# A change to a kernel

A Trainium2 kernel in raw Bass. Each change is traced through the code before it is run; then its result is given, and at the end why.

## The inputs

From the reference program:

~~~python
D_MODEL = 1024
BATCH = 1
SEQ = 256
DEPTH = 2
MLA_HEADS = 16
MLA_NOPE_DIM = 64
MLA_ROPE_DIM = 32
MLA_QK_DIM = MLA_NOPE_DIM + MLA_ROPE_DIM
MLA_V_DIM = 64
MLA_Q_RANK = 768
MLA_KV_RANK = 256
ROPE_THETA = 10000.0
Q_BLOCK = 128
LRU_WIDTH = 1024
LRU_BLOCKS = 4
LRU_BLOCK_W = LRU_WIDTH // LRU_BLOCKS
CONV_WIDTH = 4
LRU_C = 8.0
SWA_HEADS = 16
SWA_KV_HEADS = 2
SWA_GROUP = SWA_HEADS // SWA_KV_HEADS
SWA_HEAD_DIM = 64
WINDOW = 128
N_BRANCH = 3
D_FF = 4 * D_MODEL
EPS = 1e-6
IN_SIZES = (MLA_Q_RANK, MLA_KV_RANK, MLA_ROPE_DIM, LRU_WIDTH, LRU_WIDTH,
            SWA_HEADS * SWA_HEAD_DIM, SWA_KV_HEADS * SWA_HEAD_DIM, SWA_KV_HEADS * SWA_HEAD_DIM,
            N_BRANCH * D_MODEL)
D_IN = sum(IN_SIZES)
kernel_name = "hybrid_mla_rglru_swa_gated_block"
~~~

The reference program's inputs, by name, type and shape:

~~~text
x: float32 [1, 256, 1024]
norm1: float32 [2, 1024]
w_in: float32 [2, 1024, 7456]
mla_q_a_norm: float32 [2, 768]
mla_kv_a_norm: float32 [2, 256]
w_uq: float32 [2, 768, 1536]
w_ukv: float32 [2, 256, 2048]
mla_q_norm: float32 [2, 96]
mla_k_norm: float32 [2, 96]
conv_w: float32 [2, 4, 1024]
conv_b: float32 [2, 1024]
w_rg_a: float32 [2, 4, 256, 256]
b_rg_a: float32 [2, 1024]
w_rg_x: float32 [2, 4, 256, 256]
b_rg_x: float32 [2, 1024]
lru_lambda: float32 [2, 1024]
swa_q_norm: float32 [2, 64]
swa_k_norm: float32 [2, 64]
swa_sinks: float32 [2, 16]
w_branch: float32 [2, 3, 1024, 1024]
w_out: float32 [2, 1024, 1024]
norm2: float32 [2, 1024]
w_ff1: float32 [2, 1024, 4096]
w_ff2: float32 [2, 4096, 1024]
~~~

## The kernel

This version passes the check below. Parts that the changes do not touch are left out, as marked.

~~~python
from contextlib import ExitStack
import concourse.bass as bass
from concourse import mybir
F32 = mybir.dt.float32
F32R = mybir.dt.float32r
ACT = mybir.ActivationFunctionType
ALU = mybir.AluOpType
AX = mybir.AxisListType
P = 128
DEPTH = 2
D = 1024
SEQ = 256
DC = D // P
HEADS = 16
NOPE, ROPE = 64, 32
QRANK, KVRANK = 768, 256
EPS = 1e-6
NEG = -1e30
RING = 3
UNIT = 16 * P
U_CQ, U_CKV, U_KK, U_LX, U_SQ, U_SV, U_RA, U_RX, U_LG = 0, 3, 4, 5, 9, 13, 14, 15, 16
U_UQ, U_UK, U_UV, U_GB, U_BB, U_GC, U_GA, U_BC, U_BA = 20, 28, 29, 30, 34, 38, 42, 46, 50
U_OUT, U_FF, UNITS = 54, 58, 90
UQ_COLS, SV_COLS = 12 * P, 8 * P
T_CQ, T_CKV, T_KK, T_LX, T_SQ, T_SV, T_RA, T_RX, T_LG = 0, 3, 4, 5, 9, 13, 14, 18, 22
T_UQ, T_UK, T_UV, T_GB, T_BB, T_GC, T_GA, T_BC, T_BA = 26, 34, 38, 42, 46, 50, 54, 58, 62
T_OUT, FILLS = 66, 70
E_N1, E_CQ, E_KK, E_N2, MEANS = 0, 1, 2, 3, 4
M_SQ, M_UQ, M_UK, SUMS = 0, 4, 12, 16
C_SQ, C_UQ, C_UK, TOK = 0, 32, 160, 192
SPREAD = (("q", 0), ("q", 1), ("q", 2), ("q", 3), ("k", 0), ("q", 4), ("k", 1), ("q", 5), ("k", 2),
          ("q", 6), ("k", 3), ("q", 7))
SPREAD_AT = -3
FF_J = 16
PARAM_SIZES = (("g1", 8), ("cqg", 6), ("ckvg", 2), ("qge", 1), ("qgo", 1), ("kng", 1), ("krg", 1),
               ("sqg", 1), ("skg", 1), ("cw0", 8), ("cw1", 8), ("cw2", 8), ("cw3", 8), ("cb", 8),
               ("bra", 8), ("brx", 8), ("lam", 8), ("g2", 8), ("sink", 16))
PCOL, NPAR = {}, 0
for _name, _n in PARAM_SIZES:
    PCOL[_name] = NPAR
    NPAR += _n
DVE_CHAIN = 136
ACT_CHAIN = 4
class Signal:
    def __init__(self, sem, per_layer, credit=0):
        self.sem, self.per, self.credit = sem, per_layer, credit
    def at(self, layer, n):
        return layer * self.per + (self.credit + n)
def trunk(nc, x_in, stream, params, cs_tab, mats, masks, out):
    with ExitStack() as ctx:
        def sb(name, shape, dt=F32):
            return ctx.enter_context(nc.sbuf_tensor(name, shape, dt))
        def sig(name, per, credit=0):
            return Signal(ctx.enter_context(nc.semaphore(name)), per, credit)
# ... lines 55 to 57 left out
        xT = sb("xT", [P, DC, SEQ])
        H_hi, H_lo = sb("H_hi", [P, DC, SEQ], F32R), sb("H_lo", [P, DC, SEQ], F32R)
        Y_hi, Y_lo = sb("Y_hi", [P, DC, SEQ], F32R), sb("Y_lo", [P, DC, SEQ], F32R)
        Z_hi, Z_lo = sb("Z_hi", [P, DC, SEQ], F32R), sb("Z_lo", [P, DC, SEQ], F32R)
        QA = sb("QA", [P, HEADS, SEQ])
        XR = sb("XR", [P, DC, SEQ + 4])
        AB = sb("AB", [P, HEADS, SEQ])
        XC = sb("XC", [P, DC, SEQ])
        SQ = sb("SQ", [P, DC, SEQ])
        KK = sb("KK", [P, 2, SEQ])
        SV = sb("SV", [P, 2, P])
        sq_t = sb("sq_t", [P, 2, 512])
        sd = sb("sd", [P, 2, 512])
        shift = sb("shift", [P, SEQ])
        S = sb("S", [P, 2, 2, 384])
        PT = sb("PT", [P, 2, 2, 384])
# ... lines 74 to 76 left out
        csg = sb("csg", [P, 2, SEQ])
        mat = sb("mat", [P, 8, P])
        mask = sb("mask", [P, 5 * P])
        zero = sb("zero", [P, P], F32R)
        eps = sb("eps", [P, 1])
        hb = sb("hb", [P, 2, DC])
        mark = sb("mark", [P, 4])
        ls = sb("ls", [P, 2, DC])
        spt = sb("spt", [P, 5, DC])
        nm = sb("nm", [P, 2, 4])
        se = sb("se", [P, 2, 4])
        tok = sb("tok", [P, TOK])
        rs = sb("rs", [P, 2, 4])
        V = XC[:, :, :].rearrange("p c t -> p (c t)").rearrange("p (k n) -> p k n", k=2)
        M1024, IDENT, M768, M256, MEVEN, MODD, M64, M32 = range(8)
        def pc(name, i=0, n=1):
            return pl[:, PCOL[name] + i:PCOL[name] + i + n]
        acc = ctx.enter_context(nc.psum_tensor("acc", [P, 3, 512], F32))
        big = ctx.enter_context(nc.psum_tensor("big", [P, 4, 512], F32))
        po = ctx.enter_context(nc.psum_tensor("po", [P, 512], F32))
# ... lines 97 to 99 left out
        unit_used = sig("unit_used", UNITS, RING)
# ... lines 101 to 103 left out
        par_in, mat_in, tab_in = sig("par_in", 0), sig("mat_in", 0), sig("tab_in", 0)
        mean_in = sig("mean_in", 0)
        setup = sig("setup", 0)
        lam_exp = sig("lam_exp", 2)
        x_ready = sig("x_ready", 4, 4)
        x_squared = sig("x_squared", 8)
        summed = sig("summed", SUMS)
        tok_root = sig("tok_root", 4)
        tok_inv = sig("tok_inv", 3)
        fanned = sig("fanned", len(SPREAD))
        spread = sig("spread", len(SPREAD))
        scaled = sig("scaled", len(SPREAD))
        mean_done = sig("mean_done", MEANS)
        root_done = sig("root_done", MEANS)
        normed = sig("normed", MEANS, 2)
        xn_ready = sig("xn_ready", 8)
        lat_ready = sig("lat_ready", 4)
        h_hi, h_lo = sig("h_hi", 8), sig("h_lo", 8)
        lat_hi, lat_lo = sig("lat_hi", 4), sig("lat_lo", 4)
        conv_ready = sig("conv_ready", 4)
        xc_hi, xc_lo = sig("xc_hi", 4), sig("xc_lo", 4)
        rope_in = sig("rope_in", 9)
# ... lines 126 to 162 left out
        def filled(l, t):
            s, n = ends[t]
            return s.sem, s.at(l, n)
        def read_out(l, t):
            s = evacuated[t % 2]
            return s.sem, s.at(l, t // 2 + 1)
        block = ctx.enter_context(nc.Block())
        @block.sync
        def _(sp_):
            sp_.dma_start(mat[:, M1024, :], mats[:, M1024, :]).then_inc(mean_in.sem, 16)
            for half in range(2):
                c = slice(4 * half, 4 * half + 4)
                sp_.dma_start(xT[:, c, :], x_in[:, c, :]).then_inc(x_in_sem[half].sem, 16)
                if half == 0:
                    sp_.dma_start(raw[:, 0, :], stream[0, :, :]).then_inc(raw_in[0].sem, 16)
            sp_.dma_start(par[:, :, :], params).then_inc(par_in.sem, 16)
            sp_.dma_start(raw[:, 1, :], stream[1, :, :]).then_inc(raw_in[1].sem, 16)
            sp_.dma_start(raw[:, 2, :], stream[2, :, :]).then_inc(raw_in[2].sem, 16)
            sp_.dma_start(mat[:, M1024 + 1:, :], mats[:, M1024 + 1:, :]).then_inc(mat_in.sem, 16)
            sp_.dma_start(cs[:, :, :], cs_tab).then_inc(tab_in.sem, 16)
            sp_.dma_start(mask[:, :], masks).then_inc(tab_in.sem, 16)
# ... lines 184 to 188 left out
            sp_.wait_ge(x_ready.sem, x_ready.at(DEPTH - 1, 4))
            sp_.dma_start(out, xT[:, :, :]).then_inc(out_done.sem, 16)
            sp_.wait_ge(out_done.sem, 16)
        @block.scalar
        def _(act):
            sc = nc.scalar
            def split_hi(l, u, cols=UNIT, it=0, slot=None):
                s = u % RING if slot is None else slot
                act.wait_ge(raw_in[s].sem, l * raw_in[s].per + it * 32 + 16 * (u // RING + 1))
                act.wait_ge(unit_used.sem, l * UNITS + it * 6 + (u + 1))
                sc.activation(whi[:, s, 0:cols], raw[:, s, 0:cols], ACT.Copy).then_inc(hi_ready.sem, 1)
            def bank(t):
                return acc[:, t % 2, :]
            def two(ap):
                return ap.rearrange("p c t -> p (c t)")
            def evac_copy(l, t, dst, func=ACT.Copy, **kw):
                act.wait_ge(*filled(l, t))
                sc.activation(dst, bank(t), func, **kw).then_inc(evacuated[t % 2].sem, 1)
            def evac_conv(l, g):
                t = T_LX + g
                act.wait_ge(*filled(l, t))
                sc.activation(XR[:, 2 * g:2 * g + 2, 3:259], bank(t), ACT.Copy)
                for h in range(2):
                    c = 2 * g + h
                    last = sc.activation(XC[:, c, :], acc[:, t % 2, 256 * h:256 * h + 256], ACT.Identity,
                                         bias=pc("cb", c), scale=pc("cw3", c))
                last.then_inc(evacuated[t % 2].sem, 1)
            def squares(l, m, t):
                if m == 1:
                    act.wait_ge(mean_done.sem, mean_done.at(l, E_KK + 1))
                elif m:
                    act.wait_ge(summed.sem, summed.at(l, m - 1))
                sc.activation(sq_t[:, (m + 1) % 2, :], bank(t), ACT.Square)\
                  .then_inc(evacuated[t % 2].sem, 1)
            def token_root(l, m, c0, c1):
                b = m // 4
                act.wait_ge(summed.sem, summed.at(l, m + 1))
                sc.activation(tok[:, c0:c1], big[:, b, 0:c1 - c0], ACT.Sqrt, bias=eps[:, 0:1])\
                  .then_inc(tok_root.sem, 1)
            def root(l, e, n=512):
                act.wait_ge(mean_done.sem, mean_done.at(l, e + 1))
                act.wait_ge(normed.sem, normed.at(l, e - 1))
                sc.activation(sd[:, e % 2, 0:n], acc[:, 2, 0:n], ACT.Sqrt, bias=eps[:, 0:1])\
                  .then_inc(root_done.sem, 1)
            def hi_pair(l, dst, g, src, ready, n, done, **kw):
                act.wait_ge(ready.sem, ready.at(l, n))
                sc.activation(dst[:, 2 * g:2 * g + 2, :], src, ACT.Copy, **kw).then_inc(done.sem, 1)
            def shift_rows(l, r, lo_src, hi_src):
                act.wait_ge(rope_in.sem, rope_in.at(l, r + 1))
                act.wait_ge(roped.sem, roped.at(l, r))
                sc.activation(shift[32:64, :], lo_src, ACT.Copy)
                sc.activation(shift[64:96, :], hi_src, ACT.Copy).then_inc(rope_shifted.sem, 1)
            def fan_and_shift(l, pos):
                n = pos - SPREAD_AT
                if 0 <= n < len(SPREAD):
# ... lines 244 to 248 left out
                    else:
                        act.wait_ge(normed.sem, normed.at(l, E_KK + 1))
                    sc.activation(sd[:, n % 2, :].rearrange("p (g f) -> p g f", g=4 * w),
                                  tok[:, c0:c0 + 4 * w].unsqueeze(2).to_broadcast([P, 4 * w, P // w]),
                                  ACT.Copy).then_inc(fanned.sem, 1)
                n = pos - 2 - SPREAD_AT
                if 0 <= n < len(SPREAD) and SPREAD[n][0] == "q":
# ... lines 256 to 271 left out
            def turn_out(l, i):
                b = i % 2
                act.wait_ge(turned.sem, turned.at(l, i + 1))
                if i >= 2:
                    act.wait_ge(o_done.sem, o_done.at(l, i - 1))
                sc.activation(PT[:, b, :, :], big[:, 2:4, 0:384], ACT.Copy).then_inc(pt_ready.sem, 1)
            def o_out(l, i):
                act.wait_ge(o_done.sem, o_done.at(l, i + 1))
                dst = (Y_hi if i < 8 else Z_hi)[:, i % 8, :]
                sc.activation(dst, po[:, 0:SEQ], ACT.Copy).then_inc(o_hi.sem, 1)
            act.wait_ge(setup.sem, 1)
            with act.Fori(0, DEPTH) as l:
                for g in range(4):
                    if g == 2:
                        split_hi(l, 0)
                    act.wait_ge(x_ready.sem, x_ready.at(l, g - 3))
                    sc.activation(QA[:, 8 + 2 * g:10 + 2 * g, :], xT[:, 2 * g:2 * g + 2, :], ACT.Square)\
                      .then_inc(x_squared.sem, 1)
                root(l, E_N1, SEQ)
                for g in range(4):
# ... lines 292 to 294 left out
                split_hi(l, 2)
                sc.activation(spt[:, 0, :], pc("lam", 0, DC), ACT.Abs).then_inc(lam_exp.sem, 1)
                act.wait_ge(lam_exp.sem, lam_exp.at(l, 1))
                sc.activation(spt[:, 1, :], spt[:, 0, :], ACT.Exp, scale=-1.0).then_inc(lam_exp.sem, 1)
                for u in range(1, 5):
                    c = 2 * (u - 1)
# ... lines 301 to 306 left out
                sc.activation(two(KK[:, :, :]), bank(T_KK), ACT.Copy)
                sc.activation(sq_t[:, 0, :], bank(T_KK), ACT.Square).then_inc(evacuated[T_KK % 2].sem, 1)
                split_hi(l, 7)
                root(l, E_CQ)
# ... lines 311 to 346 left out
                for t in (T_RA + 2, T_RA + 3):
                    act.wait_ge(*read_out(l, t))
                for c in range(DC):
                    last = sc.activation(QA[:, 8 + c, :], AB[:, c, :], ACT.Tanh, bias=ls[:, 1, c:c + 1],
                                         scale=ls[:, 1, c:c + 1])
                last.then_inc(lru_exp.sem, 1)
                for g in range(4):
# ... lines 354 to 361 left out
                    if g == 1:
                        act.wait_ge(lru_term.sem, lru_term.at(l, 1))
                        sc.activation(lterm, lterm, ACT.Sqrt, scale=0.25).then_inc(lru_root.sem, 1)
                for t in (T_LG + 2, T_LG + 3):
                    act.wait_ge(*read_out(l, t))
                sc.activation(XR[:, :, 3:259], XR[:, :, 3:259], ACT.Gelu_apprx_tanh).then_inc(lru_gelu.sem, 1)
                for g in range(8):
                    u = U_UQ + 1 + g
# ... lines 370 to 417 left out
                for u in range(U_GB + 18, U_OUT):
                    split_hi(l, u + 2)
                    if u - U_BA - 1 >= 0:
                        g = u - U_BA - 1
                        hi_pair(l, H_hi, g, XR[:, 2 * g:2 * g + 2, 3:259], sum_ready, g + 1, mg_hi, scale=0.5)
                hi_pair(l, H_hi, 3, XR[:, 6:8, 3:259], sum_ready, 4, mg_hi, scale=0.5)
                for u in range(U_OUT, U_OUT + 4):
                    split_hi(l, u + 2)
                    if u > U_OUT:
                        g = u - U_OUT - 1
                        act.wait_ge(*read_out(l, T_OUT + g))
                        sc.activation(QA[:, 8 + 2 * g:10 + 2 * g, :], xT[:, 2 * g:2 * g + 2, :], ACT.Square)\
                          .then_inc(x_squared.sem, 1)
                act.wait_ge(*read_out(l, T_OUT + 3))
                sc.activation(QA[:, 14:16, :], xT[:, 6:8, :], ACT.Square).then_inc(x_squared.sem, 1)
                root(l, E_N2, SEQ)
                for g in range(4):
                    hi_pair(l, Y_hi, g, XR[:, 2 * g:2 * g + 2, 3:259], xn_ready, 5 + g, h_hi)
                def relu_pair(j, it=0):
                    slot, u = j % 3, U_FF if j == 0 else U_FF - 1 + 2 * j
                    act.wait_ge(unit_used.sem, l * UNITS + it * 6 + (RING + u + 1))
                    sc.activation(two(QA[:, 2 * slot:2 * slot + 2, :]), acc[:, slot, :], ACT.Relu)\
                      .then_inc(f_relu.sem, 1)
                    act.wait_ge(f_relu.sem, l * FF_J + it * 3 + (j + 1))
                    sc.activation(H_hi[:, 2 * slot:2 * slot + 2, :], QA[:, 2 * slot:2 * slot + 2, :],
                                  ACT.Square).then_inc(f_hi.sem, 1)
                split_hi(l, U_FF + 2)
                relu_pair(0)
# ... lines 446 to 457 left out
        def _(dve):
            v = nc.vector
            n_chain = [0]
            def link(ins):
                n_chain[0] += 1
                return ins.then_inc(dve_chain.sem, 1)
            def split_lo(l, u, cols=UNIT, it=0):
                s = u % RING
                dve.wait_ge(hi_ready.sem, l * UNITS + it * 6 + (u + 1))
                v.tensor_tensor(wlo[:, s, 0:cols], raw[:, s, 0:cols], whi[:, s, 0:cols].bitcast(F32),
                                ALU.subtract).then_inc(lo_ready.sem, 1)
            def lo_pair(l, lo, hi, g, src, ready, n, done):
                dve.wait_ge(ready.sem, ready.at(l, n))
                v.tensor_tensor(lo[:, 2 * g:2 * g + 2, :], src, hi[:, 2 * g:2 * g + 2, :].bitcast(F32),
                                ALU.subtract).then_inc(done.sem, 1)
            v.memset(XR[:, :, 0:3], 0.0)
            v.memset(zero[:, :].bitcast(F32), 0.0)
# ... lines 475 to 486 left out
            with dve.Fori(0, DEPTH) as l:
                n_chain[0] = 0
                def linked():
                    dve.wait_ge(dve_chain.sem, dve_chain.at(l, n_chain[0]))
                def inverse(e, n=512):
                    dve.wait_ge(root_done.sem, root_done.at(l, e + 1))
                    link(v.reciprocal(sd[:, e % 2, 0:n], sd[:, e % 2, 0:n]))
                    linked()
                def norm_x(e, gain, n0):
                    hi, lo = (H_hi, H_lo) if n0 == 0 else (Y_hi, Y_lo)
                    inverse(e, SEQ)
                    for g in range(5):
                        if g < 4:
                            for c in (2 * g, 2 * g + 1):
                                last = v.scalar_tensor_tensor(XR[:, c, 3:259], xT[:, c, :], pc(gain, c),
                                                              sd[:, e % 2, 0:SEQ], ALU.mult, ALU.mult)
                            last.then_inc(xn_ready.sem, 1)
                        if g:
                            lo_pair(l, lo, hi, g - 1, XR[:, 2 * g - 2:2 * g, 3:259], h_hi, n0 + g, h_lo)
                    v.memset(mark[:, n0 // 4:n0 // 4 + 1], 0.0).then_inc(normed.sem, 1)
                def conv(g):
                    dve.wait_ge(*read_out(l, T_LX + g))
                    for k in (2, 1, 0):
                        if k < 2:
                            linked()
                        for c in (2 * g, 2 * g + 1):
                            last = v.scalar_tensor_tensor(XC[:, c, :], XR[:, c, k:k + SEQ],
                                                          pc(f"cw{k}", c), XC[:, c, :], ALU.mult, ALU.add)
                            if k:
                                link(last)
                    last.then_inc(conv_ready.sem, 1)
                def rope_add(r, rows):
                    dve.wait_ge(rope_shifted.sem, rope_shifted.at(l, r + 1))
                    for p0, dst in rows:
                        last = v.tensor_tensor(dst, dst, shift[p0:p0 + 32, :], ALU.add)
                    last.then_inc(roped.sem, 1)
                def q_rope(g):
                    rope_add(g + 1, ((64, QA[64:96, 2 * g, :]), (32, QA[32:64, 2 * g + 1, :])))
                link(v.tensor_copy(pl[:, :], par[:, bass.ds(l, 1), :].rearrange("p a n -> p (a n)")))
                linked()
                v.tensor_scalar(hb[:, 0, :], pc("bra", 0, 8), 0.5, None, ALU.mult)
                v.tensor_scalar(hb[:, 1, :], pc("brx", 0, 8), 0.5, None, ALU.mult)
                split_lo(l, 0)
                norm_x(E_N1, "g1", 0)
                split_lo(l, 1)
                split_lo(l, 2)
                def chained(ins):
                    link(ins)
                    linked()
                e_, r_, z_, z2, s_ = (spt[:, k, :] for k in (1, 2, 2, 3, 4))
# ... lines 537 to 558 left out
                for c in range(8):
# ... lines 560 to 563 left out
                    if c % 2:
                        last.then_inc(lat_ready.sem, 1)
                v.memset(mark[:, 3:4], 0.0).then_inc(normed.sem, 1)
                split_lo(l, 8)
                for g in range(4):
# ... lines 569 to 577 left out
                v.tensor_tensor(KK[:, 1, :], KK[:, 1, :], cs[:, 2, :], ALU.mult).then_inc(rope_in.sem, 1)
                v.memset(mark[:, 2:3], 0.0).then_inc(normed.sem, 1)
                conv(0)
                rope_add(0, ((64, KK[64:96, 1, :]), (32, KK[32:64, 1, :])))
# ... lines 582 to 590 left out
                split_lo(l, 18)
                dve.wait_ge(*read_out(l, T_RX + 3))
                dve.wait_ge(*read_out(l, T_RX + 2))
                link(v.scalar_tensor_tensor(AB[:, 8:16, :], AB[:, 8:16, :], 1.0, XC[:, :, :],
                                            ALU.add, ALU.mult))
# ... lines 596 to 599 left out
                v.scalar_tensor_tensor(QA[:, 8:16, :], QA[:, 0:8, :], 1.0, QA[:, 8:16, :],
                                       ALU.add, ALU.mult).then_inc(lru_term.sem, 1)
                split_lo(l, 20, UQ_COLS)
                dve.wait_ge(lru_root.sem, lru_root.at(l, 1))
# ... lines 604 to 612 left out
                for g in range(4):
                    v.tensor_tensor(XC[:, 2 * g:2 * g + 2, :], XC[:, 2 * g:2 * g + 2, :],
                                    XR[:, 2 * g:2 * g + 2, 3:259], ALU.mult).then_inc(ob_ready.sem, 1)
                def token_inverse(r, c0, c1):
                    dve.wait_ge(tok_root.sem, tok_root.at(l, r + 1))
                    v.reciprocal(tok[:, c0:c1], tok[:, c0:c1]).then_inc(tok_inv.sem, 1)
                def scale_heads(pos):
                    n = pos - 1 - SPREAD_AT
                    if 0 <= n < len(SPREAD):
                        kind, g = SPREAD[n]
                        dve.wait_ge(spread.sem, spread.at(l, n + 1))
                        if kind == "q":
                            qf = QA[:, 2 * g:2 * g + 2, :].rearrange("p c t -> p (c t)")
                            v.tensor_tensor(qf, qf, acc[:, 2, :], ALU.mult).then_inc(scaled.sem, 1)
                            dve.wait_ge(scaled.sem, scaled.at(l, n + 1))
                            v.tensor_tensor(QA[:, 2 * g:2 * g + 2, :], QA[:, 2 * g:2 * g + 2, :],
                                            csg[:, :, :], ALU.mult).then_inc(rope_in.sem, 1)
                        else:
                            for h in range(2):
                                p0 = 64 * h
                                kd = AB[p0:p0 + 64, 4 * g + h:4 * g + h + 3:2, :]
                                last = v.scalar_tensor_tensor(
                                    kd, kd, pc("kng")[p0:p0 + 64, :],
                                    acc[p0:p0 + 64, 2, :].rearrange("p (c t) -> p c t", c=2),
                                    ALU.mult, ALU.mult)
                            last.then_inc(scaled.sem, 1)
                def rope_heads(pos):
                    n = pos - 2 - SPREAD_AT
                    if 0 <= n < len(SPREAD) and SPREAD[n][0] == "q":
                        q_rope(SPREAD[n][1])
# ... lines 643 to 702 left out
                def o_rest(i):
                    dve.wait_ge(o_hi.sem, o_hi.at(l, i + 1))
                    hi, lo = (Y_hi, Y_lo) if i < 8 else (Z_hi, Z_lo)
                    v.tensor_tensor(lo[:, i % 8, :], po[:, 0:SEQ], hi[:, i % 8, :].bitcast(F32),
                                    ALU.subtract).then_inc(o_lo.sem, 1)
                def gate_mul(dst, th, t):
                    dve.wait_ge(*filled(l, t))
                    return v.scalar_tensor_tensor(dst, th, 1.0, acc[:, t % 2, :].rearrange(
                        "p (c t) -> p c t", c=2), ALU.add, ALU.mult)
                for s in range(18):
# ... lines 713 to 718 left out
                    if 5 <= s <= 8:
                        t = T_GB + s - 1
                        c = 2 * (s - 5)
                        dve.wait_ge(*read_out(l, T_GB + s - 5))
                        gate_mul(XR[:, c:c + 2, 3:259], XR[:, c:c + 2, 3:259], t)\
                            .then_inc(evacuated[t % 2].sem, 1)
                    if s == 17:
                        t = T_BC
                        dve.wait_ge(*read_out(l, T_GC))
                        dve.wait_ge(*filled(l, t))
                        tm = QA[:, 0:2, :]
                        gate_mul(tm, AB[:, 0:2, :], t).then_inc(evacuated[t % 2].sem, 1)
                        dve.wait_ge(*read_out(l, t))
                        link(v.tensor_tensor(XR[:, 0:2, 3:259], XR[:, 0:2, 3:259], tm, ALU.add))
                    split_lo(l, u + 2)
# ... lines 734 to 739 left out
                for k in range(1, 8):
                    t, c = T_BC + k, 2 * (k % 4)
                    tm = QA[:, c:c + 2, :]
                    dve.wait_ge(*read_out(l, T_GC + k))
                    gate_mul(tm, AB[:, (0 if k < 4 else 8) + c:(0 if k < 4 else 8) + c + 2, :], t)\
                        .then_inc(evacuated[t % 2].sem, 1)
                    dve.wait_ge(*read_out(l, t))
                    last = v.tensor_tensor(XR[:, c:c + 2, 3:259], XR[:, c:c + 2, 3:259], tm, ALU.add)
                    if k < 4:
# ... lines 749 to 754 left out
                        split_lo(l, U_BC + k + 3)
                    if k >= 4:
                        dve.wait_ge(mg_hi.sem, mg_hi.at(l, k - 3))
                        v.scalar_tensor_tensor(H_lo[:, c:c + 2, :], XR[:, c:c + 2, 3:259], 0.5,
                                               H_hi[:, c:c + 2, :].bitcast(F32), ALU.mult, ALU.subtract)\
                         .then_inc(mg_lo.sem, 1)
                split_lo(l, U_OUT + 2)
                for g in range(4):
                    t = T_OUT + g
                    if g == 0:
                        split_lo(l, U_OUT + 3)
                    dve.wait_ge(*filled(l, t))
                    v.tensor_tensor(xT[:, 2 * g:2 * g + 2, :], xT[:, 2 * g:2 * g + 2, :],
                                    acc[:, t % 2, :].rearrange("p (c t) -> p c t", c=2), ALU.add)\
                     .then_inc(evacuated[t % 2].sem, 1)
                    if g < 2:
                        split_lo(l, U_OUT + 4 + g)
                norm_x(E_N2, "g2", 4)
                def relu_rest(j, it=0):
                    slot, n = j % 3, l * FF_J + it * 3 + (j + 1)
                    fr, fq = QA[:, 2 * slot:2 * slot + 2, :], QA[:, 6 + 2 * slot:8 + 2 * slot, :]
                    dve.wait_ge(f_relu.sem, n)
                    v.tensor_tensor(fq, fr, fr, ALU.mult).then_inc(f_square.sem, 1)
                    dve.wait_ge(f_square.sem, n)
                    dve.wait_ge(f_hi.sem, n)
                    v.tensor_tensor(H_lo[:, 2 * slot:2 * slot + 2, :], fq,
                                    H_hi[:, 2 * slot:2 * slot + 2, :].bitcast(F32), ALU.subtract)\
                     .then_inc(f_lo.sem, 1)
                split_lo(l, U_FF + 2)
                relu_rest(0)
                split_lo(l, U_FF + 3)
                with dve.Fori(0, 4) as it:
                    for j in range(1, 4):
                        relu_rest(j, it)
                        split_lo(l, U_FF + 2 + 2 * j, it=it)
                        split_lo(l, U_FF + 3 + 2 * j, it=it)
                for j in range(13, FF_J):
                    relu_rest(j)
                    if j < FF_J - 1:
                        split_lo(l, U_FF + 2 + 2 * j)
                        split_lo(l, U_FF + 3 + 2 * j)
                for g in range(4):
                    if g < 3:
                        dve.wait_ge(mlp_done.sem, mlp_done.at(l, g + 1))
                    else:
                        dve.wait_ge(unit_used.sem, unit_used.at(l, UNITS))
                    v.tensor_tensor(xT[:, 2 * g:2 * g + 2, :], xT[:, 2 * g:2 * g + 2, :],
                                    big[:, g, :].rearrange("p (c t) -> p c t", c=2), ALU.add)\
                     .then_inc(x_ready.sem, 1)
                assert n_chain[0] == DVE_CHAIN, n_chain[0]
        @block.gpsimd
        def _(pool):
            for l in range(DEPTH):
                pool.wait_ge(ob_ready.sem, ob_ready.at(l, 4))
                pool.wait_ge(roped.sem, roped.at(l, 1))
                nc.gpsimd.memset(AB[96:128, 0:16:2, :], 0.0).then_inc(k_rows.sem, 1)
                nc.gpsimd.memset(AB[0:32, 1:16:2, :], 0.0).then_inc(k_rows.sem, 1)
                nc.gpsimd.tensor_copy(AB[64:96, 0:16:2, :], KK[64:96, 1:2, :].to_broadcast([32, 8, SEQ]))\
                  .then_inc(k_rows.sem, 1)
                nc.gpsimd.tensor_copy(AB[32:64, 1:16:2, :], KK[32:64, 1:2, :].to_broadcast([32, 8, SEQ]))\
                  .then_inc(k_rows.sem, 1)
        @block.tensor
        def _(pe):
            mm = nc.tensor.matmul
            def product(dst, s, col, hi, lo, first, last, **kw):
                w_hi, w_lo = whi[:, s, col:col + P], wlo[:, s, col:col + P]
                mm(dst, w_hi, hi, start=first, stop=False, **kw)
                mm(dst, w_hi, lo, start=False, stop=False, **kw)
                return mm(dst, w_lo, hi, start=False, stop=last, **kw)
            def arriving(l, bank, u, kc, op, ready, n0):
                for k in range(kc):
                    if k % 2 == 0:
                        pe.wait_ge(ready.sem, ready.at(l, n0 + k // 2 + 1))
                    if k == 0:
                        mm(acc[:, bank, :], zero[:, :], op[0][:, 0:2, :].rearrange("p c t -> p (c t)"),
                           start=True, stop=False, skip_group_check=True)
                    for h in range(2):
                        last = product(acc[:, bank, 256 * h:256 * h + 256], u % RING, (h * kc + k) * P,
                                       op[0][:, k, :], op[1][:, k, :], False, k == kc - 1,
                                       skip_group_check=True)
                last.then_inc(unit_used.sem, 1)
            def pair(l, u, t, op, kc, arrive=None):
                pe.wait_ge(lo_ready.sem, lo_ready.at(l, u + 1))
                pe.wait_ge(*read_out(l, t - 2))
                if arrive:
                    arriving(l, t % 2, u, kc, op, *arrive)
                    return
                for h in range(2):
                    for k in range(kc):
                        last = product(acc[:, t % 2, 256 * h:256 * h + 256], u % RING, (h * kc + k) * P,
                                       op[0][:, k, :], op[1][:, k, :], k == 0, k == kc - 1)
                last.then_inc(unit_used.sem, 1)
            def mean(l, e, half, m, n, last):
                for k, src in enumerate(m):
                    ins = mm(acc[:, 2, 256 * half:256 * half + 256], mat[:, n, :], src,
                             start=(k == 0), stop=(k == len(m) - 1))
                if last:
                    ins.then_inc(mean_done.sem, 1)
            def mean_pair(l, e, t, m0, m1):
                pe.wait_ge(*read_out(l, t))
                pe.wait_ge(root_done.sem, root_done.at(l, e))
                b = e % 2
                mean(l, e, 0, [sq_t[:, b, 0:256]], m0, False)
                mean(l, e, 1, [sq_t[:, b, 256:512]], m1, True)
            def sums(l, m, t, m0, m1, step):
                c0 = (m % 4) * 4 * (P // step)
                pe.wait_ge(*read_out(l, t))
                w = P // step
                for c in range(2):
                    for half in range(2):
                        at = c0 + (2 * c + half) * w
                        cols = slice(256 * c + 128 * half, 256 * c + 128 * half + 128)
                        last = mm(big[:, m // 4, at:at + w], sq_t[:, (m + 1) % 2, cols],
                                  mat[:, m1 if c else m0, 0:P:step], start=True, stop=True)
                last.then_inc(summed.sem, 1)
            def spread_root(l, pos):
                n = pos - SPREAD_AT
                if not 0 <= n < len(SPREAD):
                    return
                pe.wait_ge(fanned.sem, fanned.at(l, n + 1))
                if n:
                    pe.wait_ge(scaled.sem, scaled.at(l, n))
                for c in range(4):
                    cols = slice(128 * c, 128 * c + 128)
                    last = mm(acc[:, 2, cols], sd[:, n % 2, cols], mat[:, IDENT, :], start=True, stop=True)
                last.then_inc(spread.sem, 1)
            def mean_x(l, e, n0):
                if e == E_N2:
                    pe.wait_ge(scaled.sem, scaled.at(l, len(SPREAD)))
                for g in range(4):
                    pe.wait_ge(x_squared.sem, x_squared.at(l, n0 + g + 1))
                    for k in (2 * g, 2 * g + 1):
                        ins = mm(acc[:, 2, 0:256], mat[:, M1024, :], QA[:, 8 + k, :], start=(k == 0),
                                 stop=(k == 7))
                ins.then_inc(mean_done.sem, 1)
            def scores(l, i):
                if i >= 8:
                    if i == 8:
                        pe.wait_ge(k_rows.sem, k_rows.at(l, 4))
                    pe.wait_ge(scaled.sem, scaled.at(l, SPREAD.index(("k", (i - 8) // 2)) + 1))
                    pe.wait_ge(roped.sem, roped.at(l, i - 8 + 2))
                if i:
                    pe.wait_ge(masked.sem, masked.at(l, i))
                for j in range(2):
                    if i < 8:
                        q, k = SQ[64 * j:64 * j + 64, i, :], KK[64 * j:64 * j + 64, 0, :]
                    else:
                        q, k = QA[:, 2 * (i - 8) + j, :], AB[:, 2 * (i - 8) + j, :]
                    mm(big[:, j, 0:128], q[:, 0:128], k[:, 0:128], start=True, stop=True)
                    last = mm(big[:, j, 128:384], q[:, 128:256], k[:, 0:256], start=True, stop=True)
                last.then_inc(scores_done.sem, 1)
            def turn(l, i):
                pe.wait_ge(probs_ready.sem, probs_ready.at(l, i + 1))
                if i:
                    pe.wait_ge(pt_ready.sem, pt_ready.at(l, i))
                for j in range(2):
                    for k in range(3):
                        last = nc.tensor.transpose(big[:, 2 + j, 128 * k:128 * k + 128],
                                                   S[:, i % 2, j, 128 * k:128 * k + 128], mat[:, IDENT, :])
                last.then_inc(turned.sem, 1)
# ... lines 915 to 927 left out
                                  stop=(k == 1))
                last.then_inc(o_done.sem, 1)
            h_op, y_op, z_op = (H_hi, H_lo), (Y_hi, Y_lo), (Z_hi, Z_lo)
            pe.wait_ge(mean_in.sem, 16)
            pe.wait_ge(setup.sem, 1)
            with pe.Fori(0, DEPTH) as l:
                mean_x(l, E_N1, 0)
                for u in range(5):
                    pair(l, u, u, h_op, 8, (h_lo, 0) if u == 0 else None)
                pe.wait_ge(mat_in.sem, 16)
                for t in (2, 3):
                    pe.wait_ge(*read_out(l, t))
                pe.wait_ge(root_done.sem, root_done.at(l, E_CQ))
                mean(l, E_CQ, 0, [QA[:, 8 + k, :] for k in range(6)], M768, False)
                mean(l, E_CQ, 1, [QA[:, 14 + k, :] for k in range(2)], M256, True)
# ... lines 943 to 950 left out
                pe.wait_ge(lo_ready.sem, lo_ready.at(l, U_SV + 1))
                pe.wait_ge(*read_out(l, T_SV - 2))
                for k in range(2):
                    for c in range(8):
# ... lines 955 to 962 left out
                for gate in range(2):
                    u = U_RA + gate
                    pe.wait_ge(lo_ready.sem, lo_ready.at(l, u + 1))
                    for n in range(4):
                        t = T_RA + 4 * gate + n
                        pe.wait_ge(*read_out(l, t - 2))
                        if gate == 0:
                            pe.wait_ge(xc_lo.sem, xc_lo.at(l, n + 1))
# ... lines 971 to 985 left out
                for g in range(4):
                    t = T_UK + g
                    pe.wait_ge(*read_out(l, t - 2))
                    for h in range(2):
                        for k in range(2):
# ... lines 991 to 1000 left out
                for g in range(4):
                    t = T_UV + g
                    pe.wait_ge(*read_out(l, t - 2))
                    tokens = slice(128 * (g // 2), 128 * (g // 2) + 128)
                    for k in range(2):
# ... lines 1006 to 1030 left out
                for u in range(U_BC + 2, U_OUT):
                    if u == U_BA:
                        pe.wait_ge(o_lo.sem, o_lo.at(l, 16))
                    pair(l, u, T_BC + u - U_BC, y_op if u < U_BA else z_op, 8)
                for g in range(4):
                    pair(l, U_OUT + g, T_OUT + g, h_op, 8, (mg_lo, 0) if g == 0 else None)
                mean_x(l, E_N2, 4)
                def up(u, slot, it=0):
                    pe.wait_ge(lo_ready.sem, l * UNITS + it * 6 + (u + 1))
                    for h in range(2):
                        for k in range(8):
                            last = product(acc[:, slot, 256 * h:256 * h + 256], u % RING, (h * 8 + k) * P,
                                           Y_hi[:, k, :], Y_lo[:, k, :], k == 0, k == 7)
                    last.then_inc(unit_used.sem, 1)
                def down(u, j, slot, it=0, end=False):
                    pe.wait_ge(lo_ready.sem, l * UNITS + it * 6 + (u + 1))
                    pe.wait_ge(f_lo.sem, l * FF_J + it * 3 + (j + 1))
                    for m in range(8):
                        for k in range(2):
                            last = product(big[:, m // 2, 256 * (m % 2):256 * (m % 2) + 256], u % RING,
                                           (k * 8 + m) * P, H_hi[:, 2 * slot + k, :],
                                           H_lo[:, 2 * slot + k, :], False, end and k == 1,
                                           skip_group_check=True)
                        if end and m in (1, 3, 5):
                            last.then_inc(mlp_done.sem, 1)
                    last.then_inc(unit_used.sem, 1)
                pe.wait_ge(h_lo.sem, h_lo.at(l, 5))
                for b in range(4):
                    mm(big[:, b, :], zero[:, :], Y_hi[:, 0:2, :].rearrange("p c t -> p (c t)"), start=True, stop=False, skip_group_check=True)
                pe.wait_ge(lo_ready.sem, lo_ready.at(l, U_FF + 1))
                arriving(l, 0, U_FF, 8, y_op, h_lo, 4)
                with pe.Fori(0, 5) as it:
                    for m in range(3):
                        up(U_FF + 1 + 2 * m, (m + 1) % 3, it)
                        down(U_FF + 2 + 2 * m, m, m, it)
                down(UNITS - 1, 15, 0, end=True)
def kernel(**inputs):
    import numpy as np
# ... lines 1069 to 1075 left out
    aps = {k: nc.dram_tensor(f"in_{k}", v.shape, mybir.dt.from_np(v.dtype), kind="ExternalInput").ap()
           for k, v in arrays.items()}
    out = nc.dram_tensor("out_0", (P, DC, SEQ), F32, kind="ExternalOutput").ap()
# ... lines 1079 to 1091 left out
    def blocks(*sizes):
        m, at = np.zeros((P, P), np.float32), 0
        for n in sizes:
            m[at:at + n, at:at + n] = 1.0 / n
            at += n
        return m
# ... lines 1098 to 1102 left out
    before = np.where(k > q, 0, NEG).astype(np.float32)
# ... lines 1104 to 1106 left out
def pack(f):
    import numpy as np
    def stationary(w):
        kc, mc = w.shape[0] // P, w.shape[1] // P
        t = w.reshape(kc, P, mc // 2, 2, P).transpose(2, 1, 3, 0, 4)
        return [u.reshape(P, -1) for u in t]
# ... lines 1113 to 1115 left out
    for l in range(DEPTH):
# ... lines 1117 to 1154 left out
        def put(name, v):
            v = np.asarray(v)
            n = dict(PARAM_SIZES)[name]
            params[:, l, PCOL[name]:PCOL[name] + n] = v.reshape(n, P).T
# ... lines 1159 to 1165 left out
        put("kng", np.tile(kn[:64], 2))
        put("krg", np.concatenate([kn[64:][swap], kn[64:], kn[64:], kn[64:][swap]]))
        put("sqg", np.tile(f["swa_q_norm"][l], 2))
        put("skg", np.tile(f["swa_k_norm"][l], 2))
# ... lines 1170 to 1178 left out
~~~

## The check

Each version is built for the chip and then run in the instruction-level simulator with its race detector on. The run must end, and the outputs must be finite and agree with the reference within bounds. A version can fail by a data race, a semaphore race, a deadlock, NaN or inf, wrong values, a read of memory that it has not written, or a refusal by the build. The simulator fills memory that was never written with NaN and refuses most reads of bytes that still belong to an earlier tile.

## Change 1, to the kernel above

~~~diff
--- before.py
+++ after.py
@@ -25,7 +25,7 @@
 T_CQ, T_CKV, T_KK, T_LX, T_SQ, T_SV, T_RA, T_RX, T_LG = 0, 3, 4, 5, 9, 13, 14, 18, 22
 T_UQ, T_UK, T_UV, T_GB, T_BB, T_GC, T_GA, T_BC, T_BA = 26, 34, 38, 42, 46, 50, 54, 58, 62
 T_OUT, FILLS = 66, 70
-E_N1, E_CQ, E_KK, E_N2, MEANS = 0, 1, 2, 3, 4
+E_N1, E_CQ, E_KK, MEANS = 0, 1, 2, 3
 M_SQ, M_UQ, M_UK, SUMS = 0, 4, 12, 16
 C_SQ, C_UQ, C_UK, TOK = 0, 32, 160, 192
 SPREAD = (("q", 0), ("q", 1), ("q", 2), ("q", 3), ("k", 0), ("q", 4), ("k", 1), ("q", 5), ("k", 2),
@@ -39,7 +39,7 @@
 for _name, _n in PARAM_SIZES:
     PCOL[_name] = NPAR
     NPAR += _n
-DVE_CHAIN = 136
+DVE_CHAIN = 141
 ACT_CHAIN = 4
 class Signal:
     def __init__(self, sem, per_layer, credit=0):
@@ -80,6 +80,7 @@
         zero = sb("zero", [P, P], F32R)
         eps = sb("eps", [P, 1])
         hb = sb("hb", [P, 2, DC])
+        root_table = sb("root_table", [P, 1])
         mark = sb("mark", [P, 4])
         ls = sb("ls", [P, 2, DC])
         spt = sb("spt", [P, 5, DC])
@@ -107,6 +108,7 @@
         lam_exp = sig("lam_exp", 2)
         x_ready = sig("x_ready", 4, 4)
         x_squared = sig("x_squared", 8)
+        mean_2_done = sig("mean_2_done", 1)
         summed = sig("summed", SUMS)
         tok_root = sig("tok_root", 4)
         tok_inv = sig("tok_inv", 3)
@@ -116,7 +118,7 @@
         mean_done = sig("mean_done", MEANS)
         root_done = sig("root_done", MEANS)
         normed = sig("normed", MEANS, 2)
-        xn_ready = sig("xn_ready", 8)
+        xn_ready = sig("xn_ready", 4)
         lat_ready = sig("lat_ready", 4)
         h_hi, h_lo = sig("h_hi", 8), sig("h_lo", 8)
         lat_hi, lat_lo = sig("lat_hi", 4), sig("lat_lo", 4)
@@ -227,7 +229,7 @@
                   .then_inc(tok_root.sem, 1)
             def root(l, e, n=512):
                 act.wait_ge(mean_done.sem, mean_done.at(l, e + 1))
-                act.wait_ge(normed.sem, normed.at(l, e - 1))
+                act.wait_ge(normed.sem, normed.at(l, max(e - 1, 0)))
                 sc.activation(sd[:, e % 2, 0:n], acc[:, 2, 0:n], ACT.Sqrt, bias=eps[:, 0:1])\
                   .then_inc(root_done.sem, 1)
             def hi_pair(l, dst, g, src, ready, n, done, **kw):
@@ -281,6 +283,7 @@
                 sc.activation(dst, po[:, 0:SEQ], ACT.Copy).then_inc(o_hi.sem, 1)
             act.wait_ge(setup.sem, 1)
             with act.Fori(0, DEPTH) as l:
+                sc.activation(root_table[:, :], eps[:, :], ACT.Sqrt)
                 for g in range(4):
                     if g == 2:
                         split_hi(l, 0)
@@ -421,18 +424,20 @@
                         g = u - U_BA - 1
                         hi_pair(l, H_hi, g, XR[:, 2 * g:2 * g + 2, 3:259], sum_ready, g + 1, mg_hi, scale=0.5)
                 hi_pair(l, H_hi, 3, XR[:, 6:8, 3:259], sum_ready, 4, mg_hi, scale=0.5)
+                def gained(g):
+                    for c in (2 * g, 2 * g + 1):
+                        last = sc.activation(Y_hi[:, c, :], xT[:, c, :], ACT.Copy, scale=pc("g2", c))
+                    last.then_inc(h_hi.sem, 1)
+                    sc.activation(QA[:, 8 + 2 * g:10 + 2 * g, :], xT[:, 2 * g:2 * g + 2, :], ACT.Square)\
+                      .then_inc(x_squared.sem, 1)
                 for u in range(U_OUT, U_OUT + 4):
                     split_hi(l, u + 2)
                     if u > U_OUT:
                         g = u - U_OUT - 1
                         act.wait_ge(*read_out(l, T_OUT + g))
-                        sc.activation(QA[:, 8 + 2 * g:10 + 2 * g, :], xT[:, 2 * g:2 * g + 2, :], ACT.Square)\
-                          .then_inc(x_squared.sem, 1)
+                        gained(g)
                 act.wait_ge(*read_out(l, T_OUT + 3))
-                sc.activation(QA[:, 14:16, :], xT[:, 6:8, :], ACT.Square).then_inc(x_squared.sem, 1)
-                root(l, E_N2, SEQ)
-                for g in range(4):
-                    hi_pair(l, Y_hi, g, XR[:, 2 * g:2 * g + 2, 3:259], xn_ready, 5 + g, h_hi)
+                gained(3)
                 def relu_pair(j, it=0):
                     slot, u = j % 3, U_FF if j == 0 else U_FF - 1 + 2 * j
                     act.wait_ge(unit_used.sem, l * UNITS + it * 6 + (RING + u + 1))
@@ -492,18 +497,18 @@
                     dve.wait_ge(root_done.sem, root_done.at(l, e + 1))
                     link(v.reciprocal(sd[:, e % 2, 0:n], sd[:, e % 2, 0:n]))
                     linked()
-                def norm_x(e, gain, n0):
-                    hi, lo = (H_hi, H_lo) if n0 == 0 else (Y_hi, Y_lo)
+                def norm_1():
+                    e, hi, lo = E_N1, H_hi, H_lo
                     inverse(e, SEQ)
                     for g in range(5):
                         if g < 4:
                             for c in (2 * g, 2 * g + 1):
-                                last = v.scalar_tensor_tensor(XR[:, c, 3:259], xT[:, c, :], pc(gain, c),
+                                last = v.scalar_tensor_tensor(XR[:, c, 3:259], xT[:, c, :], pc("g1", c),
                                                               sd[:, e % 2, 0:SEQ], ALU.mult, ALU.mult)
                             last.then_inc(xn_ready.sem, 1)
                         if g:
-                            lo_pair(l, lo, hi, g - 1, XR[:, 2 * g - 2:2 * g, 3:259], h_hi, n0 + g, h_lo)
-                    v.memset(mark[:, n0 // 4:n0 // 4 + 1], 0.0).then_inc(normed.sem, 1)
+                            lo_pair(l, lo, hi, g - 1, XR[:, 2 * g - 2:2 * g, 3:259], h_hi, g, h_lo)
+                    v.memset(mark[:, 0:1], 0.0).then_inc(normed.sem, 1)
                 def conv(g):
                     dve.wait_ge(*read_out(l, T_LX + g))
                     for k in (2, 1, 0):
@@ -527,7 +532,7 @@
                 v.tensor_scalar(hb[:, 0, :], pc("bra", 0, 8), 0.5, None, ALU.mult)
                 v.tensor_scalar(hb[:, 1, :], pc("brx", 0, 8), 0.5, None, ALU.mult)
                 split_lo(l, 0)
-                norm_x(E_N1, "g1", 0)
+                norm_1()
                 split_lo(l, 1)
                 split_lo(l, 2)
                 def chained(ins):
@@ -758,6 +763,12 @@
                         v.scalar_tensor_tensor(H_lo[:, c:c + 2, :], XR[:, c:c + 2, 3:259], 0.5,
                                                H_hi[:, c:c + 2, :].bitcast(F32), ALU.mult, ALU.subtract)\
                          .then_inc(mg_lo.sem, 1)
+                def gained_rest(g):
+                    dve.wait_ge(h_hi.sem, h_hi.at(l, 5 + g))
+                    for c in (2 * g, 2 * g + 1):
+                        last = v.scalar_tensor_tensor(Y_lo[:, c, :], xT[:, c, :], pc("g2", c),
+                                                      Y_hi[:, c, :].bitcast(F32), ALU.mult, ALU.subtract)
+                    last.then_inc(h_lo.sem, 1)
                 split_lo(l, U_OUT + 2)
                 for g in range(4):
                     t = T_OUT + g
@@ -769,7 +780,9 @@
                      .then_inc(evacuated[t % 2].sem, 1)
                     if g < 2:
                         split_lo(l, U_OUT + 4 + g)
-                norm_x(E_N2, "g2", 4)
+                    if g:
+                        gained_rest(g - 1)
+                gained_rest(3)
                 def relu_rest(j, it=0):
                     slot, n = j % 3, l * FF_J + it * 3 + (j + 1)
                     fr, fq = QA[:, 2 * slot:2 * slot + 2, :], QA[:, 6 + 2 * slot:8 + 2 * slot, :]
@@ -783,6 +796,10 @@
                 split_lo(l, U_FF + 2)
                 relu_rest(0)
                 split_lo(l, U_FF + 3)
+                dve.wait_ge(mean_2_done.sem, mean_2_done.at(l, 1))
+                link(v.tensor_scalar(sd[:, 0, 0:SEQ], po[:, 0:SEQ], EPS, None, ALU.add))
+                linked()
+                link(v.reciprocal(sd[:, 0, 0:SEQ], sd[:, 0, 0:SEQ]))
                 with dve.Fori(0, 4) as it:
                     for j in range(1, 4):
                         relu_rest(j, it)
@@ -793,13 +810,17 @@
                     if j < FF_J - 1:
                         split_lo(l, U_FF + 2 + 2 * j)
                         split_lo(l, U_FF + 3 + 2 * j)
+                linked()
                 for g in range(4):
                     if g < 3:
                         dve.wait_ge(mlp_done.sem, mlp_done.at(l, g + 1))
                     else:
                         dve.wait_ge(unit_used.sem, unit_used.at(l, UNITS))
-                    v.tensor_tensor(xT[:, 2 * g:2 * g + 2, :], xT[:, 2 * g:2 * g + 2, :],
-                                    big[:, g, :].rearrange("p (c t) -> p c t", c=2), ALU.add)\
+                    fo = SQ[:, 2 * g:2 * g + 2, :]
+                    link(v.tensor_tensor(fo, big[:, g, :].rearrange("p (c t) -> p c t", c=2),
+                                         sd[:, 0:1, 0:SEQ].to_broadcast([P, 2, SEQ]), ALU.mult))
+                    linked()
+                    v.tensor_tensor(xT[:, 2 * g:2 * g + 2, :], xT[:, 2 * g:2 * g + 2, :], fo, ALU.add)\
                      .then_inc(x_ready.sem, 1)
                 assert n_chain[0] == DVE_CHAIN, n_chain[0]
         @block.gpsimd
@@ -876,17 +897,15 @@
                     pe.wait_ge(scaled.sem, scaled.at(l, n))
                 for c in range(4):
                     cols = slice(128 * c, 128 * c + 128)
-                    last = mm(acc[:, 2, cols], sd[:, n % 2, cols], mat[:, IDENT, :], start=True, stop=True)
+                    last = nc.tensor.transpose(acc[:, 2, cols], sd[:, n % 2, cols], mat[:, IDENT, :])
                 last.then_inc(spread.sem, 1)
-            def mean_x(l, e, n0):
-                if e == E_N2:
-                    pe.wait_ge(scaled.sem, scaled.at(l, len(SPREAD)))
+            def mean_x(l, dst, n0, done):
                 for g in range(4):
                     pe.wait_ge(x_squared.sem, x_squared.at(l, n0 + g + 1))
                     for k in (2 * g, 2 * g + 1):
-                        ins = mm(acc[:, 2, 0:256], mat[:, M1024, :], QA[:, 8 + k, :], start=(k == 0),
+                        ins = mm(dst, mat[:, M1024, :], QA[:, 8 + k, :], start=(k == 0),
                                  stop=(k == 7))
-                ins.then_inc(mean_done.sem, 1)
+                ins.then_inc(done.sem, 1)
             def scores(l, i):
                 if i >= 8:
                     if i == 8:
@@ -931,7 +950,7 @@
             pe.wait_ge(mean_in.sem, 16)
             pe.wait_ge(setup.sem, 1)
             with pe.Fori(0, DEPTH) as l:
-                mean_x(l, E_N1, 0)
+                mean_x(l, acc[:, 2, 0:SEQ], 0, mean_done)
                 for u in range(5):
                     pair(l, u, u, h_op, 8, (h_lo, 0) if u == 0 else None)
                 pe.wait_ge(mat_in.sem, 16)
@@ -1034,7 +1053,6 @@
                     pair(l, u, T_BC + u - U_BC, y_op if u < U_BA else z_op, 8)
                 for g in range(4):
                     pair(l, U_OUT + g, T_OUT + g, h_op, 8, (mg_lo, 0) if g == 0 else None)
-                mean_x(l, E_N2, 4)
                 def up(u, slot, it=0):
                     pe.wait_ge(lo_ready.sem, l * UNITS + it * 6 + (u + 1))
                     for h in range(2):
@@ -1058,7 +1076,10 @@
                 for b in range(4):
                     mm(big[:, b, :], zero[:, :], Y_hi[:, 0:2, :].rearrange("p c t -> p (c t)"), start=True, stop=False, skip_group_check=True)
                 pe.wait_ge(lo_ready.sem, lo_ready.at(l, U_FF + 1))
+                pe.wait_ge(*read_out(l, T_OUT + 2))
                 arriving(l, 0, U_FF, 8, y_op, h_lo, 4)
+                pe.wait_ge(*read_out(l, T_OUT + 3))
+                mean_x(l, po[:, 0:SEQ], 4, mean_2_done)
                 with pe.Fori(0, 5) as it:
                     for m in range(3):
                         up(U_FF + 1 + 2 * m, (m + 1) % 3, it)
~~~

### Trace

1. The diff, in order.
- `MEANS` 4 to 3 resizes `mean_done`, `root_done` and `normed`; `E_N2` goes.
- `DVE_CHAIN` becomes 141.
- New `root_table` [P,1] and semaphore `mean_2_done`; `xn_ready` per layer 8 to 4.
- `root` waits `normed.at(l, max(e - 1, 0))`; a Sqrt of `eps` opens each ACT layer.
- ACT `gained(g)` writes `Y_hi` and `QA[:, 8:16]` from `xT`; DVE `gained_rest(g)` writes `Y_lo`.
- `norm_x` becomes `norm_1`.
- DVE reads `po` into `sd[:, 0]`; the last loop scales `big` into `SQ`, then adds to `xT`.
- `spread_root` uses transpose; `mean_x` takes a destination and semaphore, and its second call moves to `po`, after the `U_FF` unit; two `read_out` waits arrive.

2. Do the per-layer counts agree?
- `normed` increments are `norm_1`, `mark[:, 3:4]` and `mark[:, 2:3]`: 3. `mean_done` and `root_done` each get N1, CQ, KK: 3.
- Is the credit of 2 really issued? The old layer 0 value for `normed.at(l, E_KK + 1)` was 5, with three increments before it, so two are. Root e=0 now waits 2, then 5 in layer 1; e=1 waits the same; e=2 waits 3, then 6. All are supplied earlier.
- `h_hi` and `h_lo` get 4+4 and `x_squared` 4+4. `xn_ready` gets 4, `mean_2_done` 1.
- Chain: old 136, minus one reciprocal in the second norm, plus `tensor_scalar`, reciprocal and four multiplies, gives 141. The assert holds.

3. Does anything deadlock around `U_OUT`=54?
- ACT: `split_hi(56)`; `split_hi(57)`, `gained(0)`; `split_hi(58)` (unit 55 used), `gained(1)`; `split_hi(59)` (unit 56 used), `gained(2)`; `gained(3)`.
- DVE: add 0, `split_lo(58)`; add 1, `split_lo(59)`, `gained_rest(0)`; add 2, `gained_rest(1)`; add 3, `gained_rest(2)`; `gained_rest(3)`.
- `split_lo(59)` needs PE unit 56, which needs `lo_ready` 57 and the read-out of fill 66, both earlier on DVE. `gained(1)` needs only add 1, before `split_lo(59)`. `gained_rest(2)` needs `gained(2)`, which follows add 2. No cycle.
- In the feed-forward part, DVE needs unit 58 for `relu_rest(0)`, then `split_lo(61)`, then `mean_2_done`. PE runs unit 58, waits on add 3, and does the mean with all squares already issued by ACT. PE needs nothing from DVE beyond that point before signalling.

4. Which waits left with the old second mean and norm?
- `scaled` at 12 guarded `acc[:, 2]`. Its next writer is `up` slot 2. PE `scores(15)` waits `roped` 9, which comes from `q_rope(7)`, after DVE waited `scaled` 12. Closed by that wait.
- Bank 0: fill 68 is `T_OUT + 2`; `pe.wait_ge(*read_out(l, T_OUT + 2))` stands before `arriving(l, 0, ...)`, whose zero matmul writes it first. Bank 1: fill 69; its wait precedes `up` slot 1.
- `big` is cleared after `h_lo` 5, now earlier. Its attention readers feed the `o_lo` 16 that PE awaited at `U_BA`, so the clear is still later.

5. Is `po` free for the mean? Its readers are `o_out` on ACT and `o_rest` on DVE. `o_rest` waits `o_hi`, so `o_lo` 16 covers both. PSUM is 3+4+1 banks, so `po` has its own bank. By the Trainium skill's PSUM page a `first_mm` clears bits only in its own bank and written quadrants; the eight-step group starts at k=0, and the open groups in `big` survive.

6. `QA` lifetime, since the mean is later than before.
- `relu_rest(0)` writes chunks 6 and 7; `relu_rest(1)` writes 8 and 9, which the mean reads. Does anything stop it? DVE waits `mean_2_done` before the loop holding j=1. `relu_pair` writes only 0 to 5. Ordered.
- `gained` writes 8 to 15 where the old squares did; the score reads precede `o_lo` 16.

7. `Y_hi`, `Y_lo`, `xT`, `pl`.
- `gained(0)` follows read-out of fill 66, so PE finished unit 54; `y_op` was last read before `U_BA`=50. The skill states that matmuls complete in program order.
- `gained_rest` writes `Y_lo` after the matching `h_hi`. The `zero` matmul reads `Y_hi[:, 0:2]` after `h_lo` 5.
- ACT also squares `xT` after the `h_hi` increment. Could the final DVE write beat it? DVE waited `mean_2_done`, PE waited `x_squared` 8. No.
- `pl` is rewritten next layer by DVE, after it saw `h_hi` 8, following ACT's last `g2` read.
- Copy with a [P,1] scale: the skill allows scale as a per-partition pointer and names separate operand handling for Copy. Without a bias operand nothing printed forbids it; this is a small builder uncertainty.

8. `sd[:, 0]`: the last PE read is spread n=10, whose `spread` DVE awaited. `tensor_scalar`, `linked()`, reciprocal, and a `linked()` before the final loop order the in-place chain. Next layer's `root` writes after four `x_ready`, each behind a linked multiply. Reading `po` is one PSUM input, as is the multiply of `big` by the broadcast `sd`.

9. `SQ` as `fo`: its PE readers, scores 0 to 7, are long done, and distinct chunks per g are followed by `linked()`. Next-layer writers come after the `x_ready` waits that ACT makes.

10. Values: the up product without 1/rms is relu'd and squared, so each token carries rms² too much. `1 / (mean + EPS)` is its exact inverse. Tokens lie on the free axis and `M1024` gives every partition the same mean, so the broadcast over c=2 is right. Residual `xT` remains unscaled.

11. `spread_root` transposes fp32 to fp32 in the same operand form as `turn`; the bank-2 value is the same as from the identity product.

12. `root_table`: Sqrt of `eps` runs after `setup`; nobody reads the result. Is `eps` filled by then? The filling line is left out. The old `root` had `setup` through PE plus a `normed` credit, so a small doubt stays.

13. Space in bytes: printed tensors 149,780, `raw`/`whi`/`wlo` at 3×2048×4 each 73,728, `pl` 440, `par` 880, `cs` at least 3,072. That makes 227,900; hidden shapes prevent an exact total, but growth is 4 bytes plus padding.

14. Weighing: no step ends in a fault. The riskiest new access is PE's late read of `QA[:, 8:16]` against `relu_rest(1)`; `dve.wait_ge(mean_2_done.sem, mean_2_done.at(l, 1))` closes it. Residual risks are the hidden `eps` line and the Copy scale operand. The forecast is a pass.

Verdict before the run: it passes the check (chance of passing: 87 in 100).

### Result

The version passed the check.

## Why change 1 passed

A near version failed with a data race:

~~~text
PsumBankConflict: PSUM bank conflict (core 0): PE WRITE(acc) and the earlier DVE READ(acc) both use PSUM bank 0, partitions 0-31, and nothing orders them: the earlier instruction is DVE instruction #404 and engine PE is only synchronized with DVE instructions through #403.
Prior Instruction I-2426 : DVE TensorTensor wait:S[unit_used]>=R[DVE_tmp_2416] out=[dt.float32@xT_set+1024:[[2048, 128], [1, 512]]] in=[dt.float32@xT_set+1024:[[2048, 128], [1, 512]], dt.float32@acc_set:[[1536, 128], [1, 512]]] op=AluOpType.add  update:S[evacuated0]++1
[cut]
~~~

From that version to this one:

~~~diff
--- before.py
+++ after.py
@@ -81,4 +81,5 @@
         eps = sb("eps", [P, 1])
         hb = sb("hb", [P, 2, DC])
+        root_table = sb("root_table", [P, 1])
         mark = sb("mark", [P, 4])
         ls = sb("ls", [P, 2, DC])
@@ -283,4 +284,5 @@
             act.wait_ge(setup.sem, 1)
             with act.Fori(0, DEPTH) as l:
+                sc.activation(root_table[:, :], eps[:, :], ACT.Sqrt)
                 for g in range(4):
                     if g == 2:
@@ -1075,5 +1077,7 @@
                     mm(big[:, b, :], zero[:, :], Y_hi[:, 0:2, :].rearrange("p c t -> p (c t)"), start=True, stop=False, skip_group_check=True)
                 pe.wait_ge(lo_ready.sem, lo_ready.at(l, U_FF + 1))
+                pe.wait_ge(*read_out(l, T_OUT + 2))
                 arriving(l, 0, U_FF, 8, y_op, h_lo, 4)
+                pe.wait_ge(*read_out(l, T_OUT + 3))
                 mean_x(l, po[:, 0:SEQ], 4, mean_2_done)
                 with pe.Fori(0, 5) as it:
~~~

The delicate place is PE's first write to `acc` bank 0 after the `U_OUT` products. The old `mean_x(l, E_N2, 4)` stood before it. Its four `x_squared` waits covered all four adds, because ACT squared each pair only after `read_out`. With the mean moved behind `arriving`, PE has `h_lo.at(l, 5)` and `lo_ready` for `U_FF`. Both come from DVE work issued before the g=2 add: `gained_rest(0)` and `split_lo(58)`.

The added `pe.wait_ge(*read_out(l, T_OUT + 2))` restores the order before the zero matmul. The near version lacks it, and its message fits. `xT_set+1024` is chunk 4, so g=2, fill 68, bank 0, `evacuated0`. DVE instruction #404 is that add, and PE is synchronized only through #403, likely the last of `gained_rest(0)`. The PE write is likely the zero matmul. The rule, that two engines on one bank need an order, is stated by the message and by the Trainium skill's PSUM page.

The second added wait, on `T_OUT + 3`, has other cover. `arriving` reaches `h_lo` 8, issued on DVE after the g=3 add, and `x_squared` 8 follows ACT's own `read_out` wait. Dropping only that wait is not run.

`root_table` has no reader and plays no part in this conflict.

On a chip. No chip run of this version is shown, and a pass in the simulator leaves that open.

The trace in hindsight. The forecast was right. Step 4 decided it: it listed the waits that left with the second mean and closed bank 0 with "`pe.wait_ge(*read_out(l, T_OUT + 2))` stands before `arriving(l, 0, ...)`". The near run confirms that this was the live risk, although step 14 ranked the late `QA[:, 8:16]` read higher. 

Recounted and holding: chain 136 - 1 + 6 = 141, `normed` waits 2 and 5, then 3 and 6, `roped` 9, eight PSUM banks, 149,780 and 227,900 bytes.

Steps 12 and 13 rested on left-out lines. The pass settles for the checker that `eps` is filled in time, that the tensors fit, and that Copy takes the `g2` column as scale (step 7).

To carry over. When a matmul group that waited on several read-outs is moved later, list each PSUM bank written in its old place and find the wait that now orders that write after the bank's last reader. A wait on a finer-grained signal, such as the first `h_lo` pair, may cover only the earlier reads.
